# A change to a kernel

A Trainium2 kernel in raw Bass. Each change is traced through the code before it is run; then its result is given, and at the end why.

## The inputs

From the reference program:

~~~python
D_MODEL = 1024
BATCH = 1
SEQ = 512
DEPTH = 1
HGRN_EXPAND = 128
HGRN_WIDTH = D_MODEL
HGRN_HEADS = HGRN_WIDTH // HGRN_EXPAND
HGRN_HEAD_V = HGRN_WIDTH // HGRN_HEADS
HGRN_CHUNK = 16
POOL_WINDOWS = (2, 4, 8, 16)
POOL_GROUPS = len(POOL_WINDOWS)
POOL_WIDTH = D_MODEL
POOL_GROUP_DIM = POOL_WIDTH // POOL_GROUPS
D_FF = 4 * D_MODEL
IN_COLS = 4 * HGRN_WIDTH + POOL_WIDTH + 2 * D_MODEL
DEEPNORM_ALPHA = (2.0 * DEPTH) ** 0.25
DEEPNORM_BETA = (8.0 * DEPTH) ** -0.25
LN_EPS = 1e-5
RMS_EPS = 1e-6
DEPTH_2 = 2
HEAD_DIM = 64
FOX_HEADS = 8
RET_HEADS = 8
FOX_WIDTH = FOX_HEADS * HEAD_DIM
RET_WIDTH = RET_HEADS * HEAD_DIM
EVEN_MIX_WIDTH = FOX_WIDTH + RET_WIDTH
FOX_Q_BLOCK = 128
RET_CHUNK = 128
EVEN_SIZES = (FOX_WIDTH, FOX_WIDTH, FOX_WIDTH, FOX_HEADS, RET_WIDTH, RET_WIDTH, RET_WIDTH, EVEN_MIX_WIDTH)
EVEN_IN = sum(EVEN_SIZES)
EVEN_SPLITS = tuple(int(v) for v in np.cumsum(EVEN_SIZES)[:-1])
NSA_HEADS = 16
NSA_KV_GROUPS = 4
N_BRANCH = 3
CMP_BLOCK = 32
def setup_inputs(seed=0):
    out = dict(first_inputs(seed))
    for name, value in second_inputs(seed + 1).items():
        if name != "x":
            out[name + "_2"] = value
    return out
def setup_inputs(seed=0):
    import zlib
    import numpy as np
    out = dict(_drawn_inputs(seed))
    spreads = {}
    factors = {'lb_logits': 5.079,
     'hgrn_norm_g': 6.294,
     'pool_scale': 3.667,
     'even_b_f_2': 41.875,
     'even_gn_g_2': 2.906,
     'odd_norm_g_2': 3.447,
     'odd_b_gate_2': 7.003,
     'odd_pe_k_2': 8.0,
     'odd_pe_v_2': 3.591}
    for name, (base, spread) in spreads.items():
        noise = np.random.default_rng([zlib.crc32(name.encode()), seed]).standard_normal(out[name].shape)
        drawn = base * np.exp(spread * noise) if base else spread * noise
        out[name] = __import__('jax').numpy.asarray(drawn.astype(out[name].dtype))
    for name, factor in factors.items():
        out[name] = (out[name] * factor).astype(out[name].dtype)
    return out
~~~

## The kernel

This version passes the check below. Parts that the changes do not touch are left out, as marked.

~~~python
from contextlib import ExitStack
import numpy as np
import concourse.bass as bass
from concourse import mybir
F32 = mybir.dt.float32
U32 = mybir.dt.uint32
F16 = mybir.dt.float16
BF16 = mybir.dt.bfloat16
ALU = mybir.AluOpType
ACT = mybir.ActivationFunctionType
AX_X = mybir.AxisListType.X
RMAX = bass.bass_isa.ReduceOp.max
P = 128
SEQ = 512
DM = 1024
TT = SEQ // P
KC = DM // P
SLOTW = 256
# ... lines 19 to 27 left out
HD = 64
NH = 16
NG = 4
NC = 31
# ... lines 32 to 86 left out
    both = np.stack([up, dn])
# ... lines 88 to 96 left out
def build(nc, a, out):
# ... lines 98 to 100 left out
    with ctx:
# ... lines 102 to 108 left out
        slab = [sb(f"slab{i}", [P, 8, SEQ]) for i in range(6)]
        side = sb("side", [P, 18, SEQ])
        res = side[:, 0:8, :].rearrange("p (t h) n -> p t (h n)", t=TT)
        scr = sb("scr", [P, 6, SEQ])
        ident = sb("ident", [P, P])
        ones = sb("ones", [P, P])
        half_mean = sb("half_mean", [P, P])
        tril = sb("tril", [P, P])
# ... lines 117 to 124 left out
        gng = sb("gng", [P, 4])
# ... lines 126 to 137 left out
        bank = ctx.enter_context(nc.psum_tensor("bank", [P, 8, SEQ], F32))
        ps = [bank[:, i, :] for i in range(8)]
        SA, SB = ps[0:4], ps[4:8]
# ... lines 141 to 256 left out
        dve_chain = sem("dve_chain")
        S = {}
# ... lines 259 to 278 left out
        def s_(name):
            if name in counted:
                return counted[name][0]
            if name not in S:
                S[name] = sem(name)
            return S[name]
        def n_(name, n):
            return n + (counted[name][1] if name in counted else 0)
        def counter():
            counts = {}
            def own(s):
                counts[s] = counts.get(s, 0) + 1
                return counts[s]
# ... lines 292 to 321 left out
        ohalves = {"o1": halves(slab[0][:, :, :]), "oe": halves(slab[2][:, :, :]), "oo": halves(slab[1][:, :, :])}
        def out_made(name, n):
            return s_("out_low"), 8 * OUTS.index(name) + n
# ... lines 325 to 331 left out
        vtok = bytok(vslab)
        prob = slab[0]
        normed = bytok(slab[5])
# ... lines 335 to 371 left out
        class Att:
            def __init__(self, name, heads, branches):
                self.name, self.heads, self.branches = name, heads, branches
                self.steps = [(m, b, parts) for m in range(heads // 2) for b in range(branches) for parts in TILES]
            def q(self, h, t):
                r = h % 2 * HD
                return slab[0][r:r + HD, h // 2, t * P:(t + 1) * P]
            def k(self, h, b, n):
                r = h % 2 * HD
                if self.name == "fox":
                    return slab[0][r:r + HD, 4 + h // 2, 0:n]
                return kdup[b][r:r + HD, h // 4, 0:n]
            def v(self, h, b, j):
                c = h * HD if self.name == "fox" else b * 256 + h // 4 * HD
                return vtok[:, j, c:c + HD]
            def bias(self, m, e, n):
                r = slice(e * HD, e * HD + HD)
                if self.name == "fox":
                    return sel[r, m, :], frow_high[r, 0:n]
                return pick[r, m, :], slope_row[r, 0:n]
            def y(self, m):
                return slab[5][:, m, :]
        FOX, NSA = Att("fox", 8, 1), Att("nsa", NH, 2)
        for x, each in (("sc", 1), ("dm", 1), ("ex", 1), ("pn", 2), ("tp0", 1), ("tp1", 1), ("te0", 1), ("te1", 1), ("pv", 1), ("y", 0)):
            both = sem("att_" + x)
            counted["fox_" + x] = both, 0
            counted["nsa_" + x] = both, each * len(FOX.steps) or FOX.heads // 2
        SCORE_SLOTS, PROB_SLOTS, TURNED_SLOTS = 2, 4, 4
        TURN_LAG, VALUE_LAG = 3, 4
        TPB = ps[4:6]
        OB = ps[6:8]
        def scores(i, e):
            return bank[:, 2 * (i % SCORE_SLOTS) + e, :]
        def probs(i, e, w):
            slot = 2 * (i % PROB_SLOTS) + e
            return scr[:, slot, 0:w] if slot < 6 else side[:, (10, 17)[e], 0:w]
# ... lines 408 to 410 left out
            c = 4 * (i % 4) + 2 * part
            return x[:, c:c + 2] if e is None else x[:, c + e:c + e + 1]
        RET_GROUPS = ((0,), (1, 3), (2,))
        RET_AT = {0: 0, 1: 512, 3: 896, 2: 1024}
# ... lines 415 to 420 stand in the diff
        def ret_weights(m, e, j):
            return ret_buffer(m)[:, e, RET_AT[j]:RET_AT[j] + (TT - j) * P]
        gates_flat = gates[:, :, :].rearrange("p t n -> p (t n)")
        def by_rows(x):
# ... lines 425 to 427 left out
        own_place = {
            slot_at("qf", 0): (by_rows(slab[1][:, 2:6, :]), f16_rows(slab[1][:, 6:8, :])),
            slot_at("qf", 1): (by_rows(slab[3][:, 0:4, :]), f16_rows(slab[3][:, 4:6, :])),
# ... lines 431 to 450 left out
        def second_of(key):
            return slot_at("vc", 0) if key == "kc" else slot_at("kf", 0) if key == "qf" else slot_at(key, 1)
# ... lines 453 to 493 left out
        def _(pool):
            def load_gain(name):
                dst, src = gain[name]
                pool.dma_start(dst, src.to_broadcast([P, DM]).rearrange("p (a n) -> p a n", a=2)).then_inc(s_(name + "_gain"), 16)
            for n in range(NSPLIT):
# ... lines 499 to 530 left out
                if n == split_index("vf", 0):
                    pool.wait_ge(s_("qf_mm"), n_("qf_mm", 4))
                    pool.dma_start(slab[3][:, :, :], cd["decay"].rearrange("p (l n) -> p l n", l=8)).then_inc(s_("decay_in"), 16)
# ... lines 534 to 540 left out
                if n == split_index("oe", 2):
                    pool.wait_ge(s_("fox_pv"), len(FOX.steps))
# ... lines 543 to 559 left out
        def _(pe):
# ... lines 561 to 652 left out
            def tok_and_norm(name, src, banks, norm, nsrc, nbanks, lag, key, fbanks, late, nlate=1, between=None):
# ... lines 654 to 673 left out
                def projected(s, w, part):
                    pe.wait_ge(s_(norm + "_ev"), n_(norm + "_ev", part.stop // HD))
# ... lines 676 to 705 left out
            def hgrn_scores(h):
                b = h % 2
                K = [kT[:, h, :]] + [side[:, 9 * b + 1 + i, :] for i in range(4)]
# ... lines 709 to 731 left out
            def hgrn_pv(h):
# ... lines 733 to 736 left out
                for j in range(TT):
                    mm = pe.matmul(SB[0][:, j * P:], vtok[:, j, h * P:(h + 1) * P],
                                   prob[:, 4 * (h % 2) + j, j * P:], start=j == 0, stop=j == TT - 1)
                mm.then_inc(s_("hg_pv"), 1)
            def hgrn_ss(h):
# ... lines 742 to 744 left out
                pe.matmul(SB[1][:, :], ones[:, :], scr[:, 3 + h % 2, :], start=True, stop=True).then_inc(s_("hg_ss"), 1)
            def attention(A):
                n, steps, N = A.name, A.steps, len(A.steps)
                for i in range(N + VALUE_LAG):
                    if i == 0:
                        gate = {"fox": "ze", "nsa": "zo"}[n]
                        pe.wait_ge(s_(gate + "_ev"), n_(gate + "_ev", 6))
                    if i == 1:
                        if n == "fox":
# ... lines 754 to 759 left out
                    if i == VALUE_LAG and n == "nsa":
                        pe.wait_ge(s_("ct_ev"), 16)
                    if i < N:
                        m, b, parts = steps[i]
# ... lines 764 to 767 left out
                            for e in range(2):
                                rows, row = A.bias(m, e, w)
                                pe.matmul(scores(i, e)[:, c:c + w], rows, row, start=c == 0, stop=False)
                        for t, c in parts:
                            w = (t + 1) * P
# ... lines 773 to 778 stand in the diff
                            pe.wait_ge(s_(n + "_pn"), n_(n + "_pn", 2 * s + e + 1))
                            if s >= 1:
                                pe.wait_ge(s_(n + f"_te{e}"), n_(n + f"_te{e}", s))
                            for j in range(width(steps[s][2]) // P):
                                mm = pe.transpose(TPB[e][:, j * P:(j + 1) * P], probs(s, e, SEQ)[:, j * P:(j + 1) * P], ident[:, :])
                            mm.then_inc(s_(n + f"_tp{e}"), 1)
                    if i >= VALUE_LAG:
                        s = i - VALUE_LAG
                        m, b, parts = steps[s]
                        ob = [OB[m % 2][e * HD:e * HD + HD, :] for e in range(2)]
                        first = b == 0 and parts == TILES[0]
                        if first:
                            if m >= 2:
                                pe.wait_ge(s_(n + "_y"), n_(n + "_y", m - 1))
                            if n == "nsa":
                                for e in range(2):
                                    pe.matmul(ob[e], vcmp[m // 4][:, m // 2 * HD:(m // 2 + 1) * HD], pcmp(2 * m + e), start=True, stop=True, skip_group_check=True)
                        for e in range(2):
                            pe.wait_ge(s_(n + f"_te{e}"), n_(n + f"_te{e}", s + 1))
                        for t, c in parts:
                            for j in range(t + 1):
                                for e in range(2):
                                    mm = pe.matmul(ob[e][:, t * P:(t + 1) * P], A.v(2 * m + e, b, j), turned_probs(s, e)[:, c + j * P:c + (j + 1) * P],
# ... lines 802 to 844 stand in the diff
                    pe.wait_ge(s_("blocks"), 2 * x + 2)
                for k in range(KC):
                    c = KC * i + k
                    mm = pe.matmul(hidden_of(x), blocks[x][:, c * NG * NC:(c + 1) * NG * NC], w[:, k, :],
# ... lines 849 to 856 left out
            def second_layer(x):
# ... lines 858 to 860 left out
                if x == 0:
                    for o in range(2):
                        for m in range(2):
                            mm = pe.matmul(SA[2][o * HD:o * HD + HD, 0:NG * NC], w2[0][:, m, :], hid[0][:, m, :],
                                           start=m == 0, stop=m == 1)
                else:
                    for g in range(NG):
                        for m in range(2):
                            mm = pe.matmul(SA[3][0:NC, g * HD:(g + 1) * HD], hid[1][:, m, g * NC:(g + 1) * NC], w2[1][:, m, :],
                                           start=m == 0, stop=m == 1)
                mm.then_inc(s_("cmp_mm"), 1)
            def compressed_scores(g):
# ... lines 873 to 877 left out
                for hg in range(4):
                    h = 4 * g + hg
                    r = h % 2 * HD
                    for t in range(TT):
                        c = (hg // 2 * TT + t) * NC
                        mm = pe.matmul(SA[2 + hg % 2][:, c:c + NC], NSA.q(h, t), kcmp[r:r + HD, g * NC:(g + 1) * NC],
# ... lines 884 to 968 left out
            feat("wa", 8, ghalves, ps, late=(s_("gated"), 8), nlate=2, between=lambda: hgrn_ss(HEADS_H - 1),
                 before={7: lambda: pe.wait_ge(s_("ga_ev"), n_("ga_ev", 8))})
            pe.wait_ge(*out_made("o1", 6))
            tok_and_norm("o1", ohalves["o1"], SA, "ln1", res, SB, 1, "up0", SA, out_made("o1", 8), nlate=2)
            for i, (kind, b) in enumerate(MLP):
# ... lines 974 to 983 left out
            tok_and_norm("dn3", hidden(3)[1], SB, "rms_e", normed, SA, 2, "qf", SB, None)
# ... lines 985 to 995 left out
            tok("vr", 2, xhalves, SB)
            pe.wait_ge(s_("kr_ev"), n_("kr_ev", 4))
            feat("ze", 8, xhalves, SA)
            pe.wait_ge(s_("vr_ev"), n_("vr_ev", 8))
# ... lines 1000 to 1010 stand in the diff
            feat("ks", 2, xhalves, SA)
            first_layer(0, 0)
            pe.wait_ge(s_("vc_ev"), n_("vc_ev", 2))
            pe.wait_ge(s_("vc_half"), 2)
# ... lines 1015 to 1018 left out
            tok("vs", 1, xhalves, VBANKS[0], between=lambda: turn_hidden(0))
# ... lines 1020 to 1039 left out
            pe.wait_ge(*out_made("oo", 7))
            tok_and_norm("oo", ohalves["oo"], SA, None, None, None, 0, None, None, out_made("oo", 8))
            assert sum(taken.values()) == len(stream)
        @block.scalar
        def _(act):
            own = counter()
            def ev(name, n, dst, func=ACT.Copy, bank=None, **kw):
# ... lines 1047 to 1049 left out
            def root(name, kind, t):
# ... lines 1051 to 1125 left out
            for t in (2, 3):
                act.wait_ge(x_in[t], 16)
                act.activation(scr[:, 0:2, :].rearrange("p a n -> p (a n)"), res[:, t, :], ACT.Abs, accum_out=xmax[:, t:t + 1]).then_inc(act_chain, 1)
# ... lines 1129 to 1166 left out
            for m in range(8):
# ... lines 1168 to 1172 left out
                act.activation(scr[:, m % 2, :], SA[m % 4][:, :], ACT.Sigmoid, scale=undo("q", m // 2)).then_inc(s_("q_sg"), 1)
# ... lines 1174 to 1181 left out
            def gate_exps(h):
                act.wait_ge(s_("hg_G"), h + 1)
                act.activation(scr[:, 2, :], scr[:, 1, :], ACT.Exp).then_inc(s_("hg_e"), 1)
                act.activation(scr[:, 0, :], scr[:, 1, :], ACT.Exp, scale=-1.0).then_inc(s_("hg_e"), 1)
# ... lines 1186 to 1200 left out
            def hgrn_gates(h):
# ... lines 1202 to 1204 left out
                if h >= 2:
# ... lines 1206 to 1208 left out
                    act.activation(scr[:, 5, :], SB[1][:, :], ACT.Ln, bias=eps[:, 1:2], scale=1.0 / P).then_inc(s_("hg_ln"), 1)
                if h < HEADS_H:
                    gate_exps(h)
                if h >= 2:
                    act.wait_ge(s_("hg_ln"), h - 1)
                    act.activation(scr[:, 5, :], scr[:, 5, :], ACT.Exp, scale=-0.5).then_inc(s_("hg_rs"), 1)
            def hgrn_copies(h):
# ... lines 1216 to 1221 left out
                act.activation(diag(prob[0:64, p0:p0 + 4, :].rearrange("p j n -> p (j n)"), 64, 64), SA[r % 4][0:64, :].rearrange("p (j n) -> p j n", j=4)[:, :, 64:P],
                               ACT.Copy).then_inc(s_("hg_eva"), 1)
# ... lines 1224 to 1227 left out
                act.activation(prob[:, p0 + 2, 3 * P:4 * P], bank[:, 3 * P:4 * P], ACT.Copy).then_inc(s_("hg_eva"), 1)
                act.wait_ge(s_("hg_eva"), own(s_("hg_eva")))
                act.wait_ge(s_("hg_lvl"), r + 3)
                act.activation(prob[:, p0 + 1, 2 * P:4 * P], SA[(r + 2) % 4][:, 0:2 * P], ACT.Copy).then_inc(s_("hg_eva"), 1)
                act.wait_ge(s_("hg_eva"), own(s_("hg_eva")))
            def hgrn_square(h):
# ... lines 1234 to 1236 left out
                act.activation(scr[:, 3 + h % 2, :], SB[0][:, :], ACT.Square).then_inc(s_("hg_sq"), 1)
                act.wait_ge(s_("hg_sq"), own(s_("hg_sq")))
            first_og = first_slot("og")
            for h in range(HEADS_H + 2):
# ... lines 1241 to 1258 left out
                if h >= 2:
                    act.wait_ge(s_("gate_x"), h - 1)
                    act.activation(ghalves[0][:, h - 2, :], qT[:, h - 2, :], ACT.Copy, scale=xsc[:, 1:2]).then_inc(s_("gate_high"), 1)
            size_of(slot_at("wa", 2))
            high(slot_at("wa", 2))
            def out_high(name, m, x, made, count):
                if m == 0:
                    act.wait_ge(s_("out_scale"), OUTS.index(name) + 1)
                act.wait_ge(s_(made), n_(made, count))
                act.activation(ohalves[name][0][:, m, :], x, ACT.Copy, scale=xsc[:, out_column(name)]).then_inc(s_("out_high"), 1)
# ... lines 1269 to 1288 left out
            for t in range(TT):
                act.activation(res[:, t, :], res[:, t, :], ACT.Copy, scale=ALPHA).then_inc(s_("res_scaled"), 1)
            def hidden_high(b, q):
# ... lines 1292 to 1296 left out
                act.activation(high_half[:, rows, :], x[:, rows, :], ACT.Copy, scale=xsc[:, HIDDEN + b:HIDDEN + b + 1]).then_inc(s_("hid_high"), 1)
# ... lines 1298 to 1343 left out
            for n in range(8):
# ... lines 1345 to 1347 left out
                ev("vf", n, vtok[:, t, s * SLOTW:(s + 1) * SLOTW], bank=SB[n % 4][:, 0:SLOTW], scale=undo("vf", s))
# ... lines 1349 to 1352 left out
            ins = act.activation(frow[0], SA[0][0:8, :], ACT.Identity, bias=bf_[:, 0:1], scale=undo("fl", 0)[0:8, :])
            ins.then_inc(s_("fl_ev"), 1)
# ... lines 1355 to 1369 left out
            for n in range(8):
# ... lines 1371 to 1373 left out
                ev("vr", n, vtok[:, t, 512 + s * SLOTW:512 + (s + 1) * SLOTW], bank=SB[n % 4][:, 0:SLOTW], scale=undo("vr", s))
                if t == 3:
                    following("vr", s)
            for m in range(8):
# ... lines 1378 to 1382 left out
                act.activation(scr[:, m % 2, :], SA[m % 4][:, :], ACT.Sigmoid, scale=undo("ze", m // 2)).then_inc(s_("ze_sg"), 1)
                act.wait_ge(s_("ze_sg"), own(s_("ze_sg")))
                if m % 2 == 0:
                    following("ze", m // 2)
            def attention(A):
# ... lines 1388 to 1395 stand in the diff
                        s = i - TURN_LAG
                        w = width(steps[s][2])
                        if s >= TURNED_SLOTS:
                            act.wait_ge(s_(n + "_pv"), n_(n + "_pv", s - TURNED_SLOTS + 1))
                        for e in range(2):
                            act.wait_ge(s_(n + f"_tp{e}"), n_(n + f"_tp{e}", s + 1))
                            act.activation(turned_probs(s, e)[:, 0:w], TPB[e][:, 0:w], ACT.Copy).then_inc(s_(n + f"_te{e}"), 1)
                    if i < N:
                        parts = steps[i][2]
                        act.wait_ge(s_(n + "_dm"), n_(n + "_dm", i + 1))
                        for e in range(2):
                            if i >= PROB_SLOTS:
                                act.wait_ge(s_(n + f"_tp{e}"), n_(n + f"_tp{e}", i - PROB_SLOTS + 1))
                            for part, (t, c) in enumerate(parts):
                                cc = slice(c, c + (t + 1) * P)
                                ins = act.activation(probs(i, e, SEQ)[:, cc], scores(i, e)[:, cc], ACT.Exp, scale=-1.0,
                                                     bias=pair_stat(tmin, i, part, e), accum_out=pair_stat(tsum, i, part, e))
                        ins.then_inc(s_(n + "_ex"), 1)
                    if i == 1 and n == "nsa":
                        compressed_copy(7)
            act.preload_act_table_set(LN_EXP)
            act.wait_ge(s_("ze_ev"), n_("ze_ev", 8))
            attention(FOX)
# ... lines 1419 to 1437 stand in the diff
                    act.wait_ge(s_("yr"), m - 1)
                root = scr[:, 3 + 2 * (m % 2), :]
                act.activation(root, ps[7][:, :], ACT.Ln, bias=eps[:, 2:3]).then_inc(s_("rt_ln"), 1)
                act.wait_ge(s_("rt_ln"), own(s_("rt_ln")))
                act.activation(root, root, ACT.Exp, scale=-0.5).then_inc(s_("rt_rs"), 1)
# ... lines 1443 to 1456 stand in the diff
            out_slots("oe")
            act.preload_act_table_set(SQRT)
            norms(None, "rms_o", SB, "kc", x="oe_x")
            def block_rows(x, name, m):
                act.wait_ge(s_(name + "_mm"), n_(name + "_mm", m + 1))
                rows = (SA, SB)[x][m][0:HD, :]
                act.activation(a2[x][0:HD, 2 * m, :], rows, ACT.Copy, scale=undo(name, 0)[0:HD, :])
                act.activation(a2[x][HD:P, 2 * m, 0:SEQ - 1], rows[:, 1:SEQ], ACT.Copy, scale=undo(name, 0)[0:HD, :]).then_inc(s_(name + "_ev"), 1)
                act.wait_ge(s_(name + "_ev"), own(s_(name + "_ev")))
            def keys_twice(x, name, m):
                act.wait_ge(s_(name + "_mm"), n_(name + "_mm", m + 1))
                rows = (SA, SB)[x][m][0:HD, :]
                act.activation(kdup[x][0:HD, 2 * m, :], rows, ACT.Copy, scale=undo(name, 0)[0:HD, :])
                act.activation(kdup[x][HD:P, 2 * m, :], rows, ACT.Copy, scale=undo(name, 0)[0:HD, :]).then_inc(s_(name + "_ev"), 1)
# ... lines 1471 to 1476 left out
            def hidden_copy(x):
                act.wait_ge(s_("cmp_t"), x + 1)
                act.activation(hid[x].rearrange("p m n -> p (m n)"), hidden_turned(x), ACT.Copy).then_inc(s_("hid_there"), 1)
# ... lines 1480 to 1484 left out
            def compressed_copy(piece):
                for n in (2 * piece, 2 * piece + 1):
                    act.wait_ge(s_("ct_mm"), n + 1)
                    act.activation(pcmp(n), SB[2 + n % 2][0:NC, :], ACT.Copy).then_inc(s_("ct_ev"), 1)
                    act.wait_ge(s_("ct_ev"), own(s_("ct_ev")))
            period("kc")
            following("kc")
            for m in range(2):
                block_rows(0, "kc", m)
# ... lines 1494 to 1513 left out
            act.activation(kcmp, SA[2][:, 0:NG * NC], ACT.Copy).then_inc(s_("cmp_ev"), 1)
# ... lines 1515 to 1523 left out
            for m in range(8):
# ... lines 1525 to 1537 left out
                if m == 1:
                    period("gl")
                    act.wait_ge(s_("cmp_mm"), 2)
                    for half in vcmp:
                        ins = act.activation(half, SA[3][0:NC, 0:256], ACT.Copy)
                    ins.then_inc(s_("cmp_ev"), 1)
                    act.wait_ge(s_("cmp_ev"), own(s_("cmp_ev")))
                    following("gl")
            for m in range(8):
# ... lines 1547 to 1551 left out
                act.activation(scr[:, m % 2, :], ZBANKS[m % 4][:, :], ACT.Sigmoid, scale=undo("zo", m // 2)).then_inc(s_("zo_sg"), 1)
# ... lines 1553 to 1565 left out
        def _(dve):
# ... lines 1567 to 1583 left out
            def out_low(name, m, x):
                dve.wait_ge(s_("out_high"), 8 * OUTS.index(name) + m + 1)
                dve.scalar_tensor_tensor(ohalves[name][1][:, m, :], x, xsc[:, out_column(name)], ohalves[name][0][:, m, :],
                                         ALU.mult, ALU.subtract).then_inc(s_("out_low"), 1)
# ... lines 1588 to 1606 left out
            def gated_scale(name):
                c, first = out_column(name), split_index(name, 0)
                dve.wait_ge(s_("out_all"), OUTS.index(name) + 1)
                if name == "oe":
                    dve.scalar_tensor_tensor(xexp[:, c], obound[:, 2:3], float(HD) ** 0.5, obound[:, 1:2], ALU.mult, ALU.max).then_inc(dve_chain, 1)
# ... lines 1612 to 1702 left out
            def add(name, n, s, t, banks, alpha):
                dve.wait_ge(s_(name + "_mm"), n_(name + "_mm", n + 1))
                r = res[:, t, s * SLOTW:(s + 1) * SLOTW]
                if name in SPLIT:
                    ins = dve.scalar_tensor_tensor(r, banks[n % 4][:, 0:SLOTW], undo(name, s), r, ALU.mult, ALU.add)
                else:
                    ins = dve.scalar_tensor_tensor(r, r, alpha, banks[n % 4][:, 0:SLOTW], ALU.mult, ALU.add)
                ins.then_inc(s_(name + "_ev"), 1)
# ... lines 1711 to 1893 left out
            def hgrn_levels(h):
                b = h % 2
                K = [kT[:, h, :]] + [side[:, 9 * b + 1 + i, :] for i in range(4)]
# ... lines 1897 to 1913 left out
                dve.tensor_tensor(K[0], K[0], scr[:, 0, :], ALU.mult).then_inc(s_("hg_lv"), 1)
# ... lines 1915 to 1928 left out
                for l in range(1, 4):
# ... lines 1930 to 1935 left out
                    if l < 3:
                        dve.tensor_tensor(by(Q[l + 1], n), by(Q[l], n), wide(mulq[:, l, 0:n], n, w), ALU.mult)
                        ins = dve.tensor_tensor(by(K[l + 1], n), by(K[l], n), wide(mulk[:, l, 0:n], n, w), ALU.mult)
                    else:
                        dve.tensor_tensor(by(Q[4], 4)[:, 2:4, :], by(Q[3], 4)[:, 2:4, :], wide(mulq[:, 3, 2:4], 2, w), ALU.mult)
                        ins = dve.tensor_tensor(by(K[4], 4)[:, 0:2, :], by(K[3], 4)[:, 0:2, :], wide(mulk[:, 3, 0:2], 2, w), ALU.mult)
                    ins.then_inc(s_("hg_lv"), 1)
            def hgrn_cumulate(h):
# ... lines 1944 to 1946 left out
                dve.tensor_tensor_scan(scr[:, 1, :], segment[:, :], scr[:, 0, :], 0.0, ALU.mult, ALU.add).then_inc(dve_chain, 1)
                dve.wait_ge(dve_chain, own(dve_chain))
                G = scr[:, 1, :].rearrange("p (s w) -> p s w", w=CH)
                dve.tensor_copy(segdec[:, 0, :], G[:, :, CH - 1]).then_inc(dve_chain, 1)
                dve.wait_ge(dve_chain, own(dve_chain))
                pairs = G.rearrange("p (i o) w -> p i o w", o=2)[:, :, 0, :]
                ends = segdec[:, 0, :].rearrange("p (i o) -> p i o", o=2)[:, :, 0]
                dve.tensor_tensor(pairs, pairs, ends.unsqueeze(2).to_broadcast([P, 16, CH]), ALU.subtract).then_inc(s_("hg_G"), 1)
# ... lines 1955 to 2016 left out
            for m in range(8):
# ... lines 2018 to 2021 left out
                dve.scalar_tensor_tensor(kT[:, m, :], ps[m][:, :], undo("wa", m // 2), kT[:, m, :], ALU.mult, ALU.mult).then_inc(dve_chain, 1)
# ... lines 2023 to 2039 left out
            for i, (kind, b) in enumerate(MLP):
                split_behind = {1: 0, 2: 1, 4: 2, 6: 3}.get(i)
                if kind == "up":
                    if split_behind is not None:
                        hidden_scale(split_behind)
                    for m in range(8):
# ... lines 2046 to 2052 left out
                        dve.tensor_tensor(hidden(b)[0][:, m, :], scr[:, m % 2, :], scr[:, m % 2, :], ALU.mult).then_inc(s_(f"hid{b}"), 1)
# ... lines 2054 to 2091 left out
            for part, (whole, rest) in enumerate(((frow[1], frow[0]), (frow[0], frow[2]))):
# ... lines 2093 to 2101 left out
            def silu(name, dst, banks, behind=None, last_after=True):
                for m in range(8):
# ... lines 2104 to 2106 left out
                    dve.scalar_tensor_tensor(dst[:, m, :], banks[m % 4][:, :], undo(name, m // 2), scr[:, m % 2, :], ALU.mult,
# ... lines 2108 to 2112 left out
            dve.tensor_reduce(xmax[:, 1:2], vtok[:, :, 0:512], mybir.AxisListType.XY, ALU.max, apply_absolute_value=True)
            dve.tensor_reduce(xmax[:, 2:3], gng[:, :], AX_X, ALU.max, apply_absolute_value=True)
            def bound_behind(name, row):
                dve.wait_ge(s_(name + "_ev"), n_(name + "_ev", row + 1))
                gate_bound(name, slab[5], row)
            def centre(s):
                dve.wait_ge(s_("vr_ev"), n_("vr_ev", TT * (s + 1)))
                v = vtok[:, :, 512 + s * SLOTW:512 + (s + 1) * SLOTW].rearrange("p t (h d) -> p t h d", d=HD)
# ... lines 2121 to 2123 left out
                dve.scalar_tensor_tensor(v, sums.unsqueeze(3).to_broadcast([P, TT, 4, HD]), -1.0 / HD, v, ALU.mult,
# ... lines 2125 to 2127 left out
            with_each[0] = lambda: centre(0)
            with_each[2] = lambda: (bound_behind("ze", 1), centre(1))
            with_each[6] = lambda: (bound_behind("ze", 5), bound_behind("ze", 6), after("ze", 3))
            silu("ze", slab[5], SA, with_each, last_after=False)
            def attention(A):
# ... lines 2133 to 2140 stand in the diff
                        out_low(name, lows[i], A.y(lows[i]))
                    if i < N:
                        dve.wait_ge(s_(n + "_sc"), n_(n + "_sc", i + 1))
                        for t, c in steps[i][2]:
                            last = bank[:, 2 * (i % SCORE_SLOTS):2 * (i % SCORE_SLOTS) + 2, c + t * P:c + (t + 1) * P]
                            ins = dve.tensor_tensor(last, last, future[:, :].unsqueeze(1).to_broadcast([P, 2, P]), ALU.add)
                        ins.then_inc(dve_chain, 1)
                        dve.wait_ge(dve_chain, own(dve_chain))
                        for part, (t, c) in enumerate(steps[i][2]):
                            ins = dve.tensor_reduce(pair_stat(tmin, i, part), bank[:, 2 * (i % SCORE_SLOTS):2 * (i % SCORE_SLOTS) + 2, c:c + (t + 1) * P],
                                                    AX_X, ALU.min)
                        ins.then_inc(s_(n + "_dm"), 1)
                    if 1 <= i < N + 1:
                        s = i - 1
                        dve.wait_ge(s_(n + "_ex"), n_(n + "_ex", s + 1))
                        m, b, parts = steps[s]
                        c = 4 * (s % 4)
                        cols_of = slice(c, c + 2 * len(parts))
                        dve.reciprocal(trec[:, cols_of], tsum[:, cols_of]).then_inc(dve_chain, 1)
                        dve.wait_ge(dve_chain, own(dve_chain))
                        for e in range(2):
                            h = 2 * m + e
                            for part, (t, c) in enumerate(parts):
                                pr = probs(s, e, SEQ)[:, c:c + (t + 1) * P]
                                if n == "fox":
                                    ins = dve.tensor_scalar(pr, pr, pair_stat(trec, s, part, e), None, ALU.mult)
                                else:
                                    ins = dve.tensor_scalar(pr, pr, pair_stat(trec, s, part, e), gates[:, t, 3 * h + 1 + b:3 * h + 2 + b],
                                                            ALU.mult, ALU.mult)
                            ins.then_inc(s_(n + "_pn"), 1)
                    if i == 1:
# ... lines 2172 to 2178 stand in the diff
                dve.wait_ge(s_(n + "_pv"), n_(n + "_pv", len(TILES) * A.branches * (m + 1)))
# ... lines 2180 to 2211 stand in the diff
            def add_positions(x, name):
                for m in range(2):
                    g = slice(2 * m, 2 * m + 2)
                    dve.wait_ge(s_(name + "_ev"), n_(name + "_ev", m + 1))
                    dve.wait_ge(s_(name + "_half"), m + 1)
# ... lines 2217 to 2225 left out
            def second_half(x, name, dst, m, shift):
                dve.wait_ge(s_(name + "_mm"), n_(name + "_mm", m + 1))
                rows = (SA, SB)[x][m][HD:P, :]
                dve.tensor_scalar(dst[0:HD, 2 * m + 1, :], rows, undo(name, 0)[HD:P, :], None, ALU.mult)
                dve.tensor_scalar(dst[HD:P, 2 * m + 1, 0:SEQ - shift], rows[:, shift:SEQ], undo(name, 0)[HD:P, :], None, ALU.mult)                    .then_inc(s_(name + "_half"), 1)
            after("kc")
            for m in range(2):
                second_half(0, "kc", a2[0], m, 1)
            dve.wait_ge(s_("nsa_in"), NSA_IN)
            add_positions(0, "kc")
# ... lines 2236 to 2258 left out
            dve.scalar_tensor_tensor(gates[:, :, :], SA[0].rearrange("p (t n) -> p t n", t=TT)[:, :, 0:48], undo("gl", 0),
                                     bgate[:, :].unsqueeze(1).to_broadcast([P, TT, 48]), ALU.mult, ALU.add).then_inc(s_("gl_ev"), 1)
            dve.wait_ge(s_("gl_ev"), own(s_("gl_ev")))
            after("gl")
            def compressed_start(g):
# ... lines 2264 to 2280 left out
                dve.tensor_tensor(x3, x3, mn.unsqueeze(2).to_broadcast([P, 16, NC]), ALU.subtract).then_inc(s_("cs_d"), 1)
                dve.wait_ge(s_("cs_d"), own(s_("cs_d")))
            def compressed_end(g):
# ... lines 2284 to 2294 left out
                dve.tensor_tensor(x3, x3, rc.unsqueeze(2).to_broadcast([P, 16, NC]), ALU.mult).then_inc(dve_chain, 1)
                dve.wait_ge(dve_chain, own(dve_chain))
                x4 = csc[b].rearrange("p (h n) -> p h n", h=4)
                dve.tensor_tensor(x4, x4, cmask.unsqueeze(1).to_broadcast([P, 4, TT * NC]), ALU.mult).then_inc(s_("cs_p"), 1)
# ... lines 2299 to 2343 left out
~~~

## The check

Each version is built for the chip and then run in the instruction-level simulator with its race detector on. The run must end, and the outputs must be finite and agree with the reference within bounds. A version can fail by a data race, a semaphore race, a deadlock, NaN or inf, wrong values, a read of memory that it has not written, or a refusal by the build. The simulator fills memory that was never written with NaN and refuses most reads of bytes that still belong to an earlier tile. The race detector takes semaphore waits and drains, with what follows from them, as order. Queue order serves between TensorE's matmuls and transposes, except in the row-tile case below; on another engine it does not order a compute instruction's write after an earlier compute instruction's read, whatever the distance. It also counts as data races, when nothing orders them, two engines on one PSUM bank and 32-partition quadrant, reads included; two matmuls from different row tiles of one tiling mode into one bank and quadrant; and two Pool instructions in which different Q7 cores both read or both write the same 16 partitions, the cores being counted from each operand's start partition. A wait on an engine's compute instruction covers its earlier compute instructions. Most reads of SBUF or PSUM bytes last written under another tensor's name are refused, padding included.

## Change 1, to the kernel above

~~~diff
--- before.py
+++ after.py
@@ -415,6 +415,8 @@
         def ret_scores(e, j):
             c = 3 * P if j == 3 else 0
             return bank[:, 2 * RET_GROUPS.index((j,) if j % 2 == 0 else (1, 3)) + e, c:c + (TT - j) * P]
+        def ret_out(m):
+            return ps[4 if m == 3 else 6]
         def ret_buffer(m):
             rows = slab[0][:, 3:8, :] if m % 2 else xT[:, 0:5, :]
             return rows.rearrange("p a n -> p (a n)").rearrange("p (e n) -> p e n", e=2)
@@ -773,6 +775,15 @@
                             for e in range(2):
                                 mm = pe.matmul(scores(i, e)[:, c:c + w], A.q(2 * m + e, t), A.k(2 * m + e, b, w), start=False, stop=t == parts[-1][0])
                         mm.then_inc(s_(n + "_sc"), 1)
+                    if n == "fox" and i == N:
+                        pe.wait_ge(s_("fox_ex"), n_("fox_ex", N - 1))
+                        pair_scores(0, 0)
+                    if n == "fox" and i == N + VALUE_LAG - 1:
+                        pe.wait_ge(s_("fox_ex"), n_("fox_ex", N))
+                        pair_scores(0, 1)
+                        for e in range(2):
+                            pe.wait_ge(s_(f"fox_te{e}"), n_(f"fox_te{e}", N))
+                        pair_scores(0, 2)
                     if TURN_LAG <= i < N + TURN_LAG:
                         s = i - TURN_LAG
                         for e in range(2):
@@ -802,43 +813,50 @@
                                                    start=n == "fox" and first and j == 0, stop=True,
                                                    skip_group_check=True)
                         mm.then_inc(s_(n + "_pv"), 1)
+            def pair_scores(m, group):
+                if m >= 1:
+                    pe.wait_ge(s_("rt_ea"), 3 * (m - 1) + group + 1)
+                    pe.wait_ge(s_("rt_ed"), 3 * (m - 1) + group + 1)
+                for j in RET_GROUPS[group]:
+                    for e in range(2):
+                        r = slice(e * HD, e * HD + HD)
+                        mm = pe.matmul(ret_scores(e, j), slab[1][r, 4 + m, j * P:(j + 1) * P], slab[1][r, m, j * P:],
+                                       start=True, stop=True)
+                mm.then_inc(s_("rt_sc"), 1)
+            def pair_variances(m):
+                pe.wait_ge(s_("rt_sq"), m + 1)
+                if m == 0:
+                    pe.wait_ge(s_("fox_y"), 4)
+                if m >= 1:
+                    pe.wait_ge(s_("rt_ln"), m)
+                pe.matmul(ps[7][:, :], half_mean[:, :], scr[:, 2, :], start=True, stop=True).then_inc(s_("rt_var"), 1)
             def retention():
-                def pair_scores(m):
-                    for group, js in enumerate(RET_GROUPS):
-                        if m >= 1:
-                            pe.wait_ge(s_("rt_ea"), 3 * (m - 1) + group + 1)
-                        for j in js:
-                            for e in range(2):
-                                r = slice(e * HD, e * HD + HD)
-                                mm = pe.matmul(ret_scores(e, j), slab[1][r, 4 + m, j * P:(j + 1) * P], slab[1][r, m, j * P:],
-                                               start=True, stop=True)
-                        mm.then_inc(s_("rt_sc"), 1)
                 def values(m):
+                    pe.wait_ge(s_("rt_ea"), 3 * m + 3)
                     pe.wait_ge(s_("rt_ed"), 3 * m + 3)
                     if m == 0:
                         pe.wait_ge(s_("vr_centred"), 2)
-                    if m >= 1:
+                        pe.wait_ge(s_("fox_y"), 3)
+                    if 1 <= m < 3:
                         pe.wait_ge(s_("rt_sq"), m)
                         pe.wait_ge(s_("rt_oc"), m)
                     for j in range(TT):
                         for e in range(2):
                             h = 2 * m + e
-                            mm = pe.matmul(ps[6][e * HD:e * HD + HD, j * P:], vtok[:, j, 512 + h * HD:512 + (h + 1) * HD],
+                            mm = pe.matmul(ret_out(m)[e * HD:e * HD + HD, j * P:], vtok[:, j, 512 + h * HD:512 + (h + 1) * HD],
                                            ret_weights(m, e, j), start=j == 0, stop=j == TT - 1)
                     mm.then_inc(s_("rt_pv"), 1)
-                def variances(m):
-                    pe.wait_ge(s_("rt_sq"), m + 1)
-                    if m >= 1:
-                        pe.wait_ge(s_("rt_ln"), m)
-                    pe.matmul(ps[7][:, :], half_mean[:, :], scr[:, 2, :], start=True, stop=True).then_inc(s_("rt_var"), 1)
-                for m in range(5):
+                for m in range(1, 5):
                     if m < 4:
-                        pair_scores(m)
-                    if m >= 2:
-                        variances(m - 2)
-                    if m >= 1:
-                        values(m - 1)
-                variances(3)
+                        for group in range(3):
+                            pair_scores(m, group)
+                    if 2 <= m < 4:
+                        pair_variances(m - 2)
+                    values(m - 1)
+                pair_variances(2)
+            def last_variance():
+                pair_variances(3)
+                pe.wait_ge(s_("rt_oc"), 4)
             def first_layer(x, i):
                 w = slot(("ck", "cv")[x] + str(i))
                 if i == 0:
@@ -1000,11 +1018,12 @@
             pe.wait_ge(s_("frow_both"), 16 * 5)
             pe.wait_ge(s_("decay_in"), 32)
             attention(FOX)
-            pe.wait_ge(s_("fox_y"), 4)
             retention()
             pe.wait_ge(s_("rt_ea"), 12)
+            pe.wait_ge(s_("rt_ed"), 12)
             pe.wait_ge(*out_made("oe", 6))
-            tok_and_norm("oe", ohalves["oe"], SA, "rms_o", normed, SB, 1, "kc", SA, out_made("oe", 8), nlate=2)
+            tok_and_norm("oe", ohalves["oe"], SA, "rms_o", normed, SB, 1, "kc", SA, out_made("oe", 8), nlate=2,
+                         between=last_variance)
             feat("vc", 2, xhalves, SB)
             pe.wait_ge(s_("kc_ev"), n_("kc_ev", 2))
             pe.wait_ge(s_("kc_half"), 2)
@@ -1388,8 +1407,8 @@
                 n, steps, N = A.name, A.steps, len(A.steps)
                 per, pairs = len(TILES) * A.branches, A.heads // 2
                 name = {"fox": "oe", "nsa": "oo"}[n]
-                highs = {VALUE_LAG + per * (m + 1) + 1: m for m in range(pairs)}
-                for i in range(max(highs) + 1):
+                highs = {VALUE_LAG + per * (m + 1) + 1: m for m in range(pairs - (n == "fox"))}
+                for i in range(N + VALUE_LAG + 2):
                     if i in highs:
                         out_high(name, highs[i], A.y(highs[i]), n + "_y", highs[i] + 1)
                     if TURN_LAG <= i < N + TURN_LAG:
@@ -1419,19 +1438,19 @@
             def ret_copies(m):
                 for group, js in enumerate(RET_GROUPS):
                     act.wait_ge(s_("rt_sc"), 3 * m + group + 1)
+                    if m == 0:
+                        act.wait_ge(s_("fox_pv"), n_("fox_pv", len(FOX.steps) - (2 if group == 0 else 1)))
                     if m >= 2:
                         act.wait_ge(s_("rt_pv"), m - 1)
-                    w = sum(TT - j for j in js) * P
-                    act.activation(ret_buffer(m)[:, :, RET_AT[js[0]]:RET_AT[js[0]] + w], bank[:, 2 * group:2 * group + 2, 0:w],
+                    j = js[0]
+                    w = (TT - j) * P
+                    act.activation(ret_buffer(m)[:, :, RET_AT[j] + P:RET_AT[j] + w], bank[:, 2 * group:2 * group + 2, P:w],
                                    ACT.Copy).then_inc(s_("rt_ea"), 1)
             def pair_square(m):
                 act.wait_ge(s_("rt_pv"), m + 1)
                 if m >= 1:
                     act.wait_ge(s_("rt_var"), m)
-                act.activation(scr[:, 2, :], ps[6][:, :], ACT.Square).then_inc(s_("rt_sq"), 1)
-                if m >= 2:
-                    act.wait_ge(s_("yr"), m - 1)
-                act.activation(scr[:, m % 2, :], ps[6][:, :], ACT.Copy).then_inc(s_("rt_oc"), 1)
+                act.activation(scr[:, 2, :], ret_out(m)[:, :], ACT.Square).then_inc(s_("rt_sq"), 1)
             def pair_root(m):
                 act.wait_ge(s_("rt_var"), m + 1)
                 if m >= 2:
@@ -1443,14 +1462,16 @@
             for m in range(5):
                 if m < 4:
                     ret_copies(m)
-                if m == 4:
+                if m == 1:
+                    out_high("oe", 3, FOX.y(3), "fox_y", 4)
+                if 2 <= m < 4:
+                    pair_root(m - 2)
+                if m == 3:
+                    out_high("oe", 4, slab[5][:, 4, :], "yr", 1)
                     out_high("oe", 5, slab[5][:, 5, :], "yr", 2)
-                if m >= 2:
-                    pair_root(m - 2)
                 if m >= 1:
                     pair_square(m - 1)
-                if m == 3:
-                    out_high("oe", 4, slab[5][:, 4, :], "yr", 1)
+            pair_root(2)
             pair_root(3)
             out_high("oe", 6, slab[5][:, 6, :], "yr", 3)
             out_high("oe", 7, slab[5][:, 7, :], "yr", 4)
@@ -2133,8 +2154,9 @@
                 n, steps, N = A.name, A.steps, len(A.steps)
                 per, pairs = len(TILES) * A.branches, A.heads // 2
                 name = {"fox": "oe", "nsa": "oo"}[n]
+                pairs -= n == "fox"
                 lows = {VALUE_LAG + per * (m + 1) + 2: m for m in range(pairs)}
-                for i in range(max(lows) + 1):
+                for i in range(max(max(lows), N) + 1):
                     if i == 6:
                         gated_scale(name)
                     if i in lows:
@@ -2172,7 +2194,7 @@
                         bound_behind({"fox": "ze", "nsa": "zo"}[n], 7)
                     if i == 2 and n == "nsa":
                         after("zo", 3)
-                    if VALUE_LAG + 1 <= i <= N + VALUE_LAG and (i - VALUE_LAG - 1) % per == per - 1:
+                    if VALUE_LAG + 1 <= i <= per * pairs + VALUE_LAG and (i - VALUE_LAG - 1) % per == per - 1:
                         pair_out(A, (i - VALUE_LAG - 1) // per)
             def pair_out(A, m):
                 n = A.name
@@ -2180,32 +2202,45 @@
                 ob = OB[m % 2]
                 dve.tensor_tensor(A.y(m), ob[:, :], slab[5][:, m, :], ALU.mult).then_inc(s_(n + "_y"), 1)
                 dve.wait_ge(s_(n + "_y"), own(s_(n + "_y")))
+            def retention_product(m):
+                dve.wait_ge(s_("rt_pv"), m + 1)
+                if m >= 2:
+                    dve.wait_ge(s_("yr"), m - 1)
+                dve.scalar_tensor_tensor(scr[:, m % 2, :], ret_out(m)[:, :], gng[:, m:m + 1], slab[5][:, 4 + m, :],
+                                         ALU.mult, ALU.mult).then_inc(s_("rt_oc"), 1)
             def retention_out(m):
                 dve.wait_ge(s_("rt_oc"), m + 1)
-                if m >= 1:
-                    dve.wait_ge(s_("yr"), m)
-                dve.scalar_tensor_tensor(scr[:, 4, :], scr[:, m % 2, :], gng[:, m:m + 1], slab[5][:, 4 + m, :], ALU.mult, ALU.mult).then_inc(dve_chain, 1)
-                dve.wait_ge(dve_chain, own(dve_chain))
                 dve.wait_ge(s_("rt_rs"), m + 1)
                 root = scr[:, 3 + 2 * (m % 2), :]
-                dve.tensor_tensor(slab[5][:, 4 + m, :], scr[:, 4, :], root, ALU.mult).then_inc(s_("yr"), 1)
+                dve.tensor_tensor(slab[5][:, 4 + m, :], scr[:, m % 2, :], root, ALU.mult).then_inc(s_("yr"), 1)
             attention(FOX)
             def ret_mask(m):
                 for group, js in enumerate(RET_GROUPS):
-                    dve.wait_ge(s_("rt_ea"), 3 * m + group + 1)
+                    dve.wait_ge(s_("rt_sc"), 3 * m + group + 1)
+                    if m == 0:
+                        dve.wait_ge(s_("fox_pv"), n_("fox_pv", len(FOX.steps) - (2 if group == 0 else 1)))
+                    if m >= 2:
+                        dve.wait_ge(s_("rt_pv"), m - 1)
                     for j in js:
-                        blocks_of = ret_buffer(m)[:, :, RET_AT[j]:RET_AT[j] + P]
-                        ins = dve.tensor_tensor(blocks_of, blocks_of, tril[:, :].unsqueeze(1).to_broadcast([P, 2, P]), ALU.mult)
+                        c = 3 * P if j == 3 else 0
+                        ins = dve.tensor_tensor(ret_buffer(m)[:, :, RET_AT[j]:RET_AT[j] + P], bank[:, 2 * group:2 * group + 2, c:c + P],
+                                                tril[:, :].unsqueeze(1).to_broadcast([P, 2, P]), ALU.mult)
                     ins.then_inc(s_("rt_ed"), 1)
-            for m in range(4):
+            ret_mask(0)
+            pair_out(FOX, 3)
+            ret_mask(1)
+            out_low("oe", 3, FOX.y(3))
+            retention_product(0)
+            for m in (2, 3):
                 ret_mask(m)
-                if m >= 2:
-                    retention_out(m - 2)
+                retention_out(m - 2)
+                retention_product(m - 1)
             out_low("oe", 4, slab[5][:, 4, :])
             out_low("oe", 5, slab[5][:, 5, :])
+            retention_product(3)
             retention_out(2)
+            out_low("oe", 6, slab[5][:, 6, :])
             retention_out(3)
-            out_low("oe", 6, slab[5][:, 6, :])
             out_low("oe", 7, slab[5][:, 7, :])
             norm_bound("rms_o")
             add_and_norm("oe", SA, 1.0, None, "rms_o", normed, SB, "kc")
~~~

### Trace

1. The hunks, in order.
- `ret_out(m)`: bank 4 for m = 3, else bank 6.
- PE `attention`: `pair_scores(0, 0)` at i = N, `pair_scores(0, 1)` and `(0, 2)` at i = N+3; banks 0–1, 2–3, 4–5; waits on `fox_ex`, `fox_te0/1`.
- PE retention: `pair_scores(m, group)` gains an `rt_ed` wait; `pair_variances` gains `fox_y` ≥ 4 at m = 0; `values` gains `rt_ea` and `fox_y` ≥ 3; `last_variance` is new.
- PE main: the `fox_y` ≥ 4 wait goes, `rt_ed` ≥ 12 comes, `between=last_variance`.
- ACT `attention`: three FOX highs in the loop, range `N + VALUE_LAG + 2`.
- ACT `ret_copies`: columns `P:w`, waits on `fox_pv`; `pair_square` loses its copy, its `yr` wait and `rt_oc`.
- ACT loop reordered.
- DVE `attention`: three pairs for FOX.
- DVE: `retention_product` reads `ret_out(m)` and raises `rt_oc`; `ret_mask` reads `bank` and waits on `rt_sc`; new order.

2. Shapes. Group 0 (j = 0): ACT copies bank columns 128:512 to `RET_AT` 128:512, DVE writes 0:128. Group 1: j = 1 has w = 384, ACT copies 128:384 to 640:896, DVE writes 512:640; j = 3 reads c = 384:512 and writes 896:1024. Group 2 (j = 2): ACT copies 128:256 to 1152:1280, DVE writes 1024:1152. A half of `ret_buffer` holds 5 × 512 / 2 = 1280 columns. Every column is written once, and both engines' SBUF destinations are disjoint. The DVE product has one PSUM input and `tril` from SBUF, which is legal.

3. The early scores on PE. `scores(i, e)` is bank 2·(i % 2) + e. `fox_ex` ≥ N−1 retires the exps of step N−2, the bank pair 0–1 when N is even; N = 4 · len(TILES) is even. `fox_ex` ≥ N frees banks 2–3. The DVE min reduce on those banks precedes each exp through `fox_dm`. For group 2, `TPB` = banks 4–5: at i = N+3 the transposes ended at i = N+2 (`i < N + TURN_LAG`), and `fox_te{e}` ≥ N covers ACT's last copies out of them. These writes are ordered. Each e goes to its own bank, so the row tiles stay apart.

4. Who reads the score banks after `rt_sc`? ACT:
`act.wait_ge(s_("rt_sc"), 3 * m + group + 1)`, then an `activation` reading `bank[:, 2 * group:2 * group + 2, P:w]`.
DVE:
`dve.wait_ge(s_("rt_sc"), 3 * m + group + 1)`, then a `tensor_tensor` reading `bank[:, 2 * group:2 * group + 2, c:c + P]`.
Before the change the DVE line was `dve.wait_ge(s_("rt_ea"), 3 * m + group + 1)` and its operand was `blocks_of` in SBUF. Both engines now read the same two banks on all 128 partitions. Does any wait put one after the other?

5. m = 0, group 0. ACT waits `rt_sc` ≥ 1 and `fox_pv` ≥ N−2. DVE waits the same two values. DVE's earlier waits: `fox_ex` ≥ N for the last normalisation, `fox_pv` for pair 2, and `out_high` ≥ 8 + 3 for `out_low` of pair 2. All are ACT instructions inside `attention(FOX)`, before `ret_copies(0)`. `rt_ea` is now waited on by PE only. ACT's earlier waits on DVE: `fox_dm` and `fox_y` ≥ 3, raised before `ret_mask(0)`. ACT never waits on `rt_ed`. `rt_sc` ≥ 1 was raised by PE at i = N, and `fox_pv` = N−2 at i = N+1; neither follows an `rt_ea` or `rt_ed` increment, since none exists yet. So ACT's read of banks 0–1, columns 128:512, and DVE's read of banks 0–1, columns 0:128, have no order. The Trainium skill, "PSUM — Partial Sum Buffer", states that two engines on one bank and quadrant collide, read against read and at disjoint columns included. The check counts this pair as a data race, and the missing order does not depend on the schedule.

6. Later trips. m = 0, group 1 (banks 2–3) and group 2 (banks 4–5): both wait `rt_sc` ≥ 2, 3 and `fox_pv` ≥ N−1, with the same gap. m = 1: PE waits `rt_ea` and `rt_ed` ≥ group+1 before overwriting, which protects the write, but both readers again start from `rt_sc` = 4, 5, 6. m = 3, group 2: `rt_sc` ≥ 12 and `rt_pv` ≥ 2 on both; DVE has seen `rt_rs` ≥ 1, which ACT raises after `ret_copies(2)` and before `ret_copies(3)`. The pair is unordered on all twelve groups.

7. The output bank. `pair_square(m)` waits `rt_pv` ≥ m+1 and reads `ret_out(m)`; `retention_product(m)` waits `rt_pv` ≥ m+1 and reads it too. For m = 0, DVE's last wait on ACT is `out_low("oe", 3, …)`, `out_high` ≥ 12, raised at ACT's m = 1 before `pair_square(0)`. No `rt_sq` wait stands on DVE and no `rt_oc` wait on ACT. Bank 6 holds a second read pair, later than step 5.

8. PE writes to `ret_out`. `values(0)` writes bank 6 = `OB[0]`, last read by `pair_out(FOX, 2)`, closed by `fox_y` ≥ 3. `values(1)`, `values(2)` wait `rt_sq` and `rt_oc` ≥ m. `values(3)` writes bank 4 after `rt_ea` and `rt_ed` ≥ 12. `pair_variances(0)` writes bank 7 = `OB[1]` after `fox_y` ≥ 4. `last_variance` waits `rt_oc` ≥ 4 before later use of `SB`; where `between` is called is left out.

9. Deadlock? `ret_mask(0)` needs `rt_sc` = 3, issued at PE i = N+3 after `fox_te` ≥ N, which ACT raises in its attention loop from `fox_pn` that DVE raised at i = N (range reaches `max(max(lows), N)`). ACT's `out_high("oe", 3)` needs `fox_y` ≥ 4, raised after `ret_mask(0)`. `values(0)` needs `rt_ea`, `rt_ed` ≥ 3, and follows `pair_scores(1, ·)`. `pair_root(0)` needs `rt_var` ≥ 1, after `pair_scores(2, ·)` and `rt_sq` ≥ 1. `pair_root(2)` waits `yr` ≥ 1 from `retention_out(0)`; `out_high("oe", 5)` waits `yr` ≥ 2, which needs `rt_rs` ≥ 2 from `pair_root(1)`, issued just before. `pair_root(3)` needs `last_variance`, behind `out_made("oe", 6)`, whose lows 4 and 5 do not need `rt_rs` ≥ 4. The printed lines show no cycle.

10. SBUF reuse. `ret_buffer(0)` lies in `xT`; the `fox_pv` waits point to `turned_probs` there, whose definition is left out. `scr[:, 0:2]` are probs slots, whose last transposes precede `rt_pv` ≥ 1 on PE. `retention_product(2)` rewrites `scr[:, 0]` after `yr` ≥ 1. `ret_buffer(1)` covers FOX q and k rows of `slab[0]`, read by score matmuls that precede `rt_sc` ≥ 4.

11. Weighing. Operands and counts are legal and no cycle appears. First met is the ACT and DVE read pair on banks 0–1 for m = 0, group 0, unordered on every schedule; the other groups and bank 6 follow. The version should fail as a PSUM bank conflict, a data race.

Verdict before the run: it fails with a data race (chance of passing: 3 in 100).

### Result

The version failed with a data race.

~~~text
PsumBankConflict: PSUM bank conflict (core 0): Activation READ(bank) and the earlier DVE READ(bank) both use PSUM bank 0, partitions 0-31, and nothing orders them: the earlier instruction is DVE instruction #1289 and engine Activation is only synchronized with DVE instructions through #1287.
Prior Instruction I-15931 : DVE TensorTensor wait:S[att_pv]>=10 out=[dt.float32@xT_set:[[4096, 128], [1280, 2], [1, 128]]] in=[dt.float32@bank_set:[[4096, 128], [512, 2], [1, 128]], dt.float32@tril_set:[[128, 128], [0, 2], [1, 128]]] op=AluOpType.mult  update:S[rt_ed]++1
Current Instruction I-12348 : ACT Activation wait:S[att_pv]>=10 out=[dt.float32@xT_set+128:[[4096, 128], [1280, 2], [1, 384]]] in=[dt.float32@bank_set+128:[[4096, 128], [512, 2], [1, 384]], 0, 1, 0] func=ActivationFunctionType.Copy  update:S[rt_ea]++1
~~~

## Trying a fix

Step 5 found it: the message's DVE #1289 raises `rt_ed`, the Activation raises `rt_ea`, and both wait `att_pv` >= 10. Steps 6 and 7 name the other places. Making DVE wait on `rt_ea`, and on `rt_sq` for the output bank, orders every pair.

~~~diff
--- before.py
+++ after.py
@@ -2204,5 +2204,5 @@
                 dve.wait_ge(s_(n + "_y"), own(s_(n + "_y")))
             def retention_product(m):
-                dve.wait_ge(s_("rt_pv"), m + 1)
+                dve.wait_ge(s_("rt_sq"), m + 1)
                 if m >= 2:
                     dve.wait_ge(s_("yr"), m - 1)
@@ -2217,5 +2217,5 @@
             def ret_mask(m):
                 for group, js in enumerate(RET_GROUPS):
-                    dve.wait_ge(s_("rt_sc"), 3 * m + group + 1)
+                    dve.wait_ge(s_("rt_ea"), 3 * m + group + 1)
                     if m == 0:
                         dve.wait_ge(s_("fox_pv"), n_("fox_pv", len(FOX.steps) - (2 if group == 0 else 1)))
~~~

Each score group is now read by ACT and then by DVE, and each output bank by the square and then by the product; `rt_sc` and `rt_pv` follow through ACT. PE already waits for both readers before it overwrites. The new risk is a cycle: `retention_product(3)` needs `rt_sq` >= 4, hence `rt_var` >= 3, which PE raises before `last_variance`, so none appears. A second fault in left-out lines, such as the place of `between`, remains possible. Chance of passing: 80 in 100.

The patched version passed the check.

The pass confirms the cure for the score banks and the second read pair on `ret_out(m)`, though no run tested either hunk alone; the patched version was not run on a chip. `ret_mask` still reads the bank directly, but the overlap of each mask with ACT's copy of its group, and of product with square, is given up. An ACT wait on `rt_ed` before each copy would also have ordered the score banks.

## Why change 1 failed

The deciding rule is in the Trainium skill, "PSUM — Partial Sum Buffer": two engines on one bank and quadrant collide, reads and disjoint columns included. In the original kernel DVE waited on `rt_ea` and masked the SBUF copy, so ACT alone read the score banks. By that page a chip would raise `PSUM_COLLISION` and return wrong data when the reads overlap (not run).

The trace in hindsight. Steps 4 and 5 decided it: both readers start from `rt_sc` and `fox_pv`, and ACT never waits on `rt_ed`. One detail of step 5 is false: it calls all of DVE's earlier waits waits on ACT instructions, but `fox_pv` is raised by PE (`mm.then_inc(s_(n + "_pv"), 1)`). The conclusion does not change, since those PE matmuls come before any `rt_ea` increment. The message confirms step 2's columns for group 0, and `att_pv>=10` gives N = 12, even as step 3 needed. Step 8 left the call site of `between` open. Step 10 inferred the place of `turned_probs` from waits, its definition being left out. Step 7's second fault was not reached in the failing run; the patched version adds the `rt_sq` wait that the step found missing.

To carry over. When a change lets a second engine read a PSUM bank directly instead of an SBUF copy, check that one reader is ordered after the other's completion, by a wait on its semaphore or through other engines, wherever both touch the same 32-partition quadrant. A shared wait on the producing matmul and disjoint columns do not separate two engines on one bank and quadrant.
